# A change to a kernel

A Trainium2 kernel in raw Bass. Each change is traced through the code before it is run; then its result is given, and at the end why.

## The inputs

From the reference program:

~~~python
D_MODEL = 1024
BATCH = 1
SEQ = 256
DEPTH = 2
CHUNK = 64
Q_BLOCK = 128
HEAD_DIM = 64
A_HEADS = 4
B_HEADS = 8
C_HEADS = 8
IDX_HEADS = 4
IDX_DIM = 64
TOPK_MAX = 256
N_BRANCHES = 3
D_FF = 4 * D_MODEL
PLE_DIM = 256
ROPE_THETA = 10000.0
EPS = 1e-6
A_QK = A_HEADS * 2 * HEAD_DIM
A_V = A_HEADS * 2 * HEAD_DIM
A_WIDTH = A_V
B_WIDTH = B_HEADS * HEAD_DIM
C_WIDTH = C_HEADS * HEAD_DIM
IN_SPLITS = (A_QK, A_QK, A_V, B_WIDTH, B_WIDTH, B_WIDTH, C_WIDTH, C_WIDTH, C_WIDTH,
             IDX_HEADS * IDX_DIM, IDX_DIM, IDX_HEADS, N_BRANCHES * D_MODEL)
W_IN_COLS = (2 * A_QK + A_V + 3 * B_WIDTH + 3 * C_WIDTH + IDX_HEADS * IDX_DIM + IDX_DIM
             + IDX_HEADS + N_BRANCHES * D_MODEL)
RET_HEADS = 4
RET_DK = 128
RET_DV = 256
RET_QK = RET_HEADS * RET_DK
RET_V = RET_HEADS * RET_DV
ROPE_BASE = 10000.0
HG_HEADS = 8
HG_DK = 128
HG_DV = 128
HG_K = HG_HEADS * HG_DK
HG_V = HG_HEADS * HG_DV
HG_BLOCK = 16
SWA_HQ = 16
SWA_HKV = 4
SWA_HD = 64
SWA_WINDOW = 128
def setup_inputs(seed=0):
    out = dict(first_inputs(seed))
    for name, value in second_inputs(seed + 1).items():
        if name != "x":
            out[name + "_2"] = value
    return out
def setup_inputs(seed=0):
    import zlib
    import numpy as np
    out = dict(_drawn_inputs(seed))
    spreads = {}
    factors = {'c_q_norm': 4.73,
     'c_k_norm': 4.968,
     'ple_norm': 4.416,
     'hgrn_norm_g_2': 24.697,
     'swa_sinks_2': 31.155}
    for name, (base, spread) in spreads.items():
        noise = np.random.default_rng([zlib.crc32(name.encode()), seed]).standard_normal(out[name].shape)
        drawn = base * np.exp(spread * noise) if base else spread * noise
        out[name] = __import__('jax').numpy.asarray(drawn.astype(out[name].dtype))
    for name, factor in factors.items():
        out[name] = (out[name] * factor).astype(out[name].dtype)
    return out
~~~

## The kernel

This version passes the check below. Parts that the changes do not touch are left out, as marked.

~~~python
import math
from contextlib import ExitStack
import numpy as np
import concourse.bass as bass
from concourse import mybir
F32 = mybir.dt.float32
F32R = mybir.dt.float32r
I32 = mybir.dt.int32
ALU = mybir.AluOpType
ACT = mybir.ActivationFunctionType
AX = mybir.AxisListType.X
P = 128
S = 256
T = S // P
D = 1024
KD = D // P
HD = 64
CH = 64
NB = 512
RAW = 4
SPLIT = 3
KT = 4
TILE = KT * NB
DEPTH = 2
TOPK = 64
IDX_HEADS = 4
# ... lines 27 to 62 left out
    parts["ret_cos"] = by_tile(np.cos(ang))
    parts["ret_sin"] = by_tile(np.sin(ang))
# ... lines 65 to 74 left out
def column_tiles(name, layer, rows, c0, n, role="block", block=None):
    for b, c in enumerate(range(0, n, NB)):
        for r in range(0, rows, KT):
            yield dict(name=name, layer=layer, row=r * P, rows=min(KT, rows - r), col=c0 + c, width=min(NB, n - c),
                       k=r, last=r + KT >= rows, role=role, block=b if block is None else block)
def down_tiles(name, layer, row, rows, j):
    for nb in range(D // NB):
        yield dict(name=name, layer=layer, row=row, rows=rows, col=nb * NB, width=NB, k=0, last=nb == D // NB - 1,
                   first=nb == 0, role="down", block=j, half=nb)
# ... lines 84 to 89 left out
                yield from column_tiles(gate, layer, KD, c, w, "gate", j)
# ... lines 91 to 99 left out
    late = n >= 1 and tiles[n - 1]["block"] == tiles[n]["block"]
# ... lines 101 to 103 left out
        if tiles[n + 1]["block"] != tiles[n]["block"]:
            return tiles[n + 1]
    return None
def schedule():
# ... lines 108 to 140 stand in the diff
        add("turn", src="S0", dst="HT", chunks=KD, gain=("mlp_norm", l))
        add("mlp", use="relu2", tiles=list(ffn_tiles(None, "w_up", "w_down", l, [(c, NB) for c in range(0, 4 * D, NB)], False)))
# ... lines 143 to 146 left out
        add("turn", src="P", dst="YT", chunks=2, gain=None, width=256)
        product("ple", "w_ple_proj", l, 0, D, rows=2, lhs="YT", **({"load": 0} if l == DEPTH - 1 else {}))
# ... lines 149 to 163 stand in the diff
        add("hgrn_finish", layer=l)
        product("gate", "w_in_2", l, 8704 + D, D, lhs="HT")
# ... lines 166 to 191 left out
def build(nc, a, out, const_at):
    stages = schedule()
    with ExitStack() as ctx:
        def sb(name, shape, dt=F32):
            return ctx.enter_context(nc.sbuf_tensor(name, [P] + shape, dt))
        def sem(name):
            return ctx.enter_context(nc.semaphore(name))
# ... lines 199 to 201 left out
        X = sb("x_residual", [T, D])
        HT = [sb(f"h_transposed_{part}", [KD, S], F32R) for part in ("high", "low")]
        YT = [sb(f"y_transposed_{part}", [KD, S], F32R) for part in ("high", "low")]
        RTR = [sb(f"router_{part}", [KD, N_EXPERTS], F32R) for part in ("high", "low")]
        PR = sb("projected", [T, 4096])
        MERGED = sb("merged", [T, D])
        S0 = sb("scratch0", [T, D])
        S1 = sb("scratch1", [T, D])
        S2 = sb("scratch2", [T, D])
# ... lines 211 to 214 left out
        STAT = sb("mean_squares", [32])
        RSTD = sb("rsqrt", [32])
        MHALF = sb("minus_half", [32])
        COS = sb("rope_cos", [T, 32])
        SIN = sb("rope_sin", [T, 32])
        GAINS = sb("gain_columns", [6, KD])
        HG = sb("head_gains", [DEPTH, 5, HD])
        SUBLN = sb("subln_gain", [DEPTH, P])
        HGN = SUBLN
# ... lines 224 to 237 left out
        NEED = sb("ties_needed", [T, 2])
# ... lines 239 to 245 stand in the diff
        SM = S0.rearrange("p t d -> p (t d)").rearrange("p (b i k) -> p b i k", b=2, i=4)
        PRf = PR.rearrange("p t d -> p (t d)")
        S0f, S1f, S2f = (b.rearrange("p t d -> p (t d)") for b in (S0, S1, S2))
        IDXM = PR[:, :, 2304:2560]
        SQ = sb("square_sums", [T])
        ROUTE = PRf[:, 6464:6592].rearrange("p (t i e) -> p t i e", t=T, i=4)
        ROUTER = PRf[:, 6400:6464].rearrange("p (k e) -> p k e", k=KD)
        RT = PRf[:, 6144:6400].rearrange("p (i t e) -> p i t e", i=2, t=T)
# ... lines 254 to 271 left out
        tile_used = sem("tile_used")
# ... lines 273 to 277 left out
        hgn_in = sem("hgrn_gains_loaded")
        lb_in = sem("lower_bounds_loaded")
# ... lines 280 to 283 left out
        dve_evac = sem("product_read_by_vector")
# ... lines 285 to 296 left out
        dve_to_act = sem("vector_to_scalar")
        act_to_dve = sem("scalar_to_vector")
# ... lines 299 to 311 left out
        xh_high = sem("expert_hidden_high_ready")
# ... lines 313 to 318 stand in the diff
        choice_ready = sem("choice_ready")
# ... lines 320 to 325 left out
        class Count:
            def __init__(self):
                self.n = {}
            def of(self, name):
                return self.n.get(name, 0)
            def add(self, name, k=1):
                self.n[name] = self.n.get(name, 0) + k
                return self.n[name]
# ... lines 334 to 338 left out
        def pair_cols(use, n):
            if use == "A":
                return n * P, 512 + n * P, [1024 + n * P] * 2, P
            if use == "C":
# ... lines 343 to 350 stand in the diff
            name, l = gain
            return GAINS[:, ("attn_norm", "mlp_norm", "ple_norm").index(name) * DEPTH + l, k:k + 1]
        J = D_EXP // NB
        h = 0
        for st in stages:
            st["h0"] = h
            if st["kind"] != "experts":
                h += len(st.get("tiles", []))
# ... lines 359 to 364 left out
            return buffer[:, slot, 0:tile["rows"] * tile["width"]].rearrange("p (k c) -> p k c", k=tile["rows"])
        def silus_before(stage):
            return sum(st["tiles"][-1]["block"] + 1 for st in stages if st["kind"] == "mlp" and st["h0"] < stage["h0"])
        static_tiles = [tile for st in stages if st["kind"] != "experts" for tile in st.get("tiles", [])]
        seen = 0
        for st in stages:
# ... lines 371 to 373 left out
        block = ctx.enter_context(nc.Block())
        @block.sync
        def _(sp):
            for h, tile in enumerate(static_tiles):
                if h >= RAW:
                    sp.wait_ge(low_ready, h - RAW + 1)
                src = a[tile["name"]][tile["layer"], tile["row"]:tile["row"] + tile["rows"] * P,
                                      tile["col"]:tile["col"] + tile["width"]].rearrange("(k p) c -> p k c", p=P)
# ... lines 382 to 385 left out
                        tile = st["tiles"][h % (PAIR // 2)]
                        src = a[tile["name"]][tile["layer"], bass.ds(expert, 1), tile["row"]:tile["row"] + tile["rows"] * P,
                                              tile["col"]:tile["col"] + tile["width"]].rearrange("e (k p) c -> p (e k) c", p=P)
# ... lines 389 to 401 left out
        def _(pe):
# ... lines 403 to 405 left out
            def tile_products(h, tile, out_of, lhs, first, last, done=0):
                pe.wait_ge(low_ready, h + 1 + done)
                high, low = tile_view(WH, h % SPLIT, tile), tile_view(WL, h % SPLIT, tile)
                for k in range(tile["rows"]):
                    begin, end = first and k == 0, last and k == tile["rows"] - 1
                    for t in range(len(out_of)):
                        nc.tensor.matmul(out_of[t], lhs(0, k, t), high[:, k], start=begin, stop=False)
                        nc.tensor.matmul(out_of[t], lhs(0, k, t), low[:, k], start=False, stop=False)
                        mm = nc.tensor.matmul(out_of[t], lhs(1, k, t), high[:, k], start=False, stop=end)
                mm.then_inc(tile_used, 1)
            def product(st):
                x = buf[st["lhs"]]
                for n, tile in enumerate(st["tiles"]):
                    if tile["k"] == 0:
                        g = len(history)
                        if g >= 2:
                            na = sum(h[0] for h in history[:g - 1])
                            nd = sum(h[1] for h in history[:g - 1])
                            if na:
                                pe.wait_ge(act_evac, na)
                            if nd:
                                pe.wait_ge(dve_evac, nd)
                        history.append({"copy": (1, 1), "gate": (1, 0)}.get(st["use"], (0, 1)))
                    tile_products(st["h0"] + n, tile, [PS[:, 2 * (g % 2) + t, 0:tile["width"]] for t in range(T)],
                                  lambda part, k, t: x[part][:, tile["k"] + k, t * P:(t + 1) * P],
                                  tile["k"] == 0, tile["last"])
# ... lines 432 to 492 left out
            def sticks(st):
                for n in range(4):
                    z = turn_qk(n * P, 512 + n * P)
                    for h in range(2):
                        rows = slice(h * HD, (h + 1) * HD)
                        nc.tensor.matmul(PS[:, 1 + h, 0:S], z[rows, S:S + P], z[rows, 0:S], start=True, stop=True)
# ... lines 499 to 504 stand in the diff
                        nc.tensor.matmul(PS[:, 5 + h, 0:P], C("later"), lg[:, 0:P], start=True, stop=True)
                        nc.tensor.matmul(PS[:, 5 + h, P:S], C("later"), lg[:, P:S], start=True, stop=False)
# ... lines 507 to 520 left out
            def retention(st):
# ... lines 522 to 597 left out
                tiles = st["tiles"]
                n_blocks = tiles[-1]["block"] + 1
                for n, tile in enumerate(tiles):
                    j, w = tile["block"], tile["width"]
# ... lines 602 to 619 left out
                        tile_products(st["h0"] + n, tile, [PS[:, bank + t, 0:w] for t in range(T)],
                                      lambda part, k, t: HT[part][:, tile["k"] + k, t * P:(t + 1) * P],
                                      tile["k"] == 0, tile["last"])
                        continue
                    if tile["first"]:
                        pe.wait_ge(hid_low, c.add("hid"))
                    tile_products(st["h0"] + n, tile, [PS[:, 4 + 2 * t + tile["half"], :] for t in range(T)],
                                  lambda part, k, t: HIDT[part][:, j % 2, k, t * P:(t + 1) * P],
                                  j == 0, j == n_blocks - 1)
# ... lines 629 to 674 left out
                        for n, tile in enumerate(st["tiles"]):
                            h = STATIC + half * (PAIR // 2) + n
                            j = tile["block"]
# ... lines 678 to 688 left out
                            turned_block = block_to_turn(st["tiles"], n)
# ... lines 690 to 703 left out
                                if tile["first"]:
# ... lines 705 to 719 left out
        def _(act):
# ... lines 721 to 728 left out
            def split_to(n):
                while split[0] < min(n, STATIC):
                    high_part(split[0], static_tiles[split[0]])
                    split[0] += 1
# ... lines 733 to 737 left out
            def setup(st):
# ... lines 739 to 752 left out
                for dst, src in loads:
                    act.dma_start(dst, src, allow_slow_non_contiguous=True).then_inc(const_in, 16)
                assert len(loads) == N_LOADS, len(loads)
                act.wait_ge(dve_to_act, c.add("dve_to_act"))
                nc.scalar.activation(COS.rearrange("p t f -> p (t f)"), COS.rearrange("p t f -> p (t f)"), ACT.Sin)
                nc.scalar.activation(SIN.rearrange("p t f -> p (t f)"), SIN.rearrange("p t f -> p (t f)"), ACT.Sin)
                nc.scalar.activation(LAME.rearrange("p l i -> p (l i)"), LAME.rearrange("p l i -> p (l i)"),
                                     ACT.Exp).then_inc(act_to_dve, 1)
# ... lines 761 to 770 stand in the diff
                act.drain().then_inc(squares, 1)
            def turn(st):
# ... lines 773 to 775 left out
                for b in range(st["chunks"] // 2):
# ... lines 777 to 779 left out
                    else:
                        for k in (2 * b, 2 * b + 1):
# ... lines 782 to 787 stand in the diff
                if "ple" in st:
                    act.dma_start(PR[:, :, 0:256], a["p"][st["ple"], 0].rearrange("(t p) d -> p t d", p=P)).then_inc(ple_in, 16)
                col = st.get("first", 0)
# ... lines 791 to 796 stand in the diff
                    if st["use"] in ("copy", "gate"):
                        act.wait_ge(tile_used, h + 1)
# ... lines 799 to 805 stand in the diff
                if "ple" in st:
                    act.wait_ge(ple_in, 16 * (st["ple"] + 1))
# ... lines 808 to 811 left out
            def pairs(st):
# ... lines 813 to 831 left out
            def sticks(st):
                for n in range(4):
# ... lines 834 to 837 left out
                    nc.scalar.activation(w, z, ACT.Abs, scale=SCALE).then_inc(act_to_dve, 1)
                    act.drain()
# ... lines 840 to 848 stand in the diff
                for n in range(RET_HEADS):
# ... lines 850 to 865 stand in the diff
                nc.scalar.activation(S2f, later, ACT.Exp).then_inc(act_to_dve, 1)
                act.wait_ge(dve_to_act, c.add("dve_to_act"))
                nc.scalar.activation(S1f, up, ACT.Exp, scale=-1.0).then_inc(act_to_dve, 1)
            def hgrn_heads(st):
                for n in range(HG_HEADS):
                    copy_qk()
                    act.wait_ge(dve_to_act, c.add("dve_to_act"))
                    nc.scalar.activation(DEC[:, n % 2], DEC[:, n % 2], ACT.Exp).then_inc(act_to_dve, 1)
            def mlp(st):
                two = st["use"] == "swiglu"
                for n, tile in enumerate(st["tiles"]):
                    h, j, w = st["h0"] + n, tile["block"], tile["width"]
                    turned_block = block_to_turn(st["tiles"], n)
# ... lines 879 to 892 left out
                split_to(st["h0"] + len(st["tiles"]) + SPLIT - 1)
# ... lines 894 to 896 left out
            def experts(st):
# ... lines 898 to 909 left out
                    high_part(STATIC + h, st["tiles"][h])
# ... lines 911 to 913 left out
                with act.Fori(0, passes * (N_EXPERTS // 2)) as i:
                    for half in range(2):
                        m = i * 2 + half
                        for n, tile in enumerate(st["tiles"]):
                            h, j = half * (PAIR // 2) + n, tile["block"]
# ... lines 919 to 923 left out
                            turned_block = block_to_turn(st["tiles"], n)
# ... lines 925 to 930 left out
                            high_part(STATIC + ahead, st["tiles"][ahead % (PAIR // 2)], (i * (PAIR // RAW), i * PAIR))
                            if tile["role"] == "gate" and tile["last"]:
                                act.wait_ge(tile_used, i * PAIR + STATIC + h + 1)
                                nc.scalar.activation(SG2[:, par], PS[:, par], ACT.Silu).then_inc(xsilu_ready, 1)
# ... lines 935 to 942 stand in the diff
                if st["kind"] in run:
# ... lines 944 to 947 left out
        def _(dve):
            c = Count()
            v = nc.vector
            split = [0]
# ... lines 952 to 955 left out
            def split_to(n):
                while split[0] < min(n, STATIC):
                    low_part(split[0], static_tiles[split[0]])
                    split[0] += 1
            def rsqrt(n, width):
                dve.drain()
                v.tensor_scalar(STAT[:, 0:n], STAT[:, 0:n], 1.0 / width, RMS_EPS, ALU.mult, ALU.add).then_inc(sums_ready, 1)
                rsqrts[0] += 1
                dve.wait_ge(rsqrt_ready, rsqrts[0])
            def group_norm(x, t, g, d, work):
                view = lambda b: b.rearrange("p t (g d) -> p t g d", g=g, d=d)
                v.tensor_tensor(work, x, x, ALU.mult)
                dve.drain()
                v.tensor_reduce(STAT[:, 0:t * g].rearrange("p (t g) -> p t g", t=t), view(work), AX, ALU.add)
                rsqrt(t * g, d)
                r = RSTD[:, 0:t * g].rearrange("p (t g) -> p t g", t=t).unsqueeze(3).broadcast_to([P, t, g, d])
                v.tensor_tensor(view(x), view(x), r, ALU.mult)
                dve.drain()
            def rope(x, g, half, cos, sin, w1, w2):
                view = lambda b: b.rearrange("p (g h d) -> p g h d", g=g, h=2, d=half)
                X4, A, B = view(x), view(w1), view(w2)
                cb = cos.unsqueeze(1).unsqueeze(1).broadcast_to([P, g, 2, half])
                sb_ = sin.unsqueeze(1).broadcast_to([P, g, half])
                v.tensor_tensor(A, X4, cb, ALU.mult)
                v.tensor_tensor(B[:, :, 0], X4[:, :, 1], sb_, ALU.mult)
                v.tensor_tensor(B[:, :, 1], X4[:, :, 0], sb_, ALU.mult)
                dve.drain()
                v.tensor_tensor(X4[:, :, 0], A[:, :, 0], B[:, :, 0], ALU.subtract)
                v.tensor_tensor(X4[:, :, 1], A[:, :, 1], B[:, :, 1], ALU.add)
# ... lines 985 to 1023 left out
            def rms_in(st):
# ... lines 1025 to 1029 left out
            def turn(st):
                high, low = buf[st["dst"]]
                for b in range(st["chunks"] // 2):
# ... lines 1033 to 1036 left out
                    else:
                        for k in (2 * b, 2 * b + 1):
                            v.scalar_tensor_tensor(out=low[:, k], in0=PS[:, 4 + b, (k % 2) * S:(k % 2 + 1) * S],
                                                   scalar=gain_col(st["gain"], k), in1=high[:, k].bitcast(F32),
                                                   op0=ALU.mult, op1=ALU.subtract)
# ... lines 1042 to 1050 stand in the diff
                    cs = slice(col, col + w)
                    ps = PS[:, 2 * (g % 2):2 * (g % 2) + 2, 0:w]
                    if use != "gate":
                        dve.wait_ge(tile_used, h + 1)
# ... lines 1055 to 1095 stand in the diff
                    dve.wait_ge(scores_full, m)
                    for h in range(2):
# ... lines 1098 to 1108 left out
            def index_select(st):
# ... lines 1110 to 1208 left out
            def a_finish(st):
# ... lines 1210 to 1216 left out
            def sticks(st):
# ... lines 1218 to 1220 left out
                for n in range(4):
                    z = PS[:, 1:3, 0:384]
                    dve.wait_ge(act_to_dve, c.add("act_to_dve"))
                    v.tensor_scalar(soft, z, SCALE, 0.0, ALU.mult, ALU.max)
                    dve.drain()
                    dve.wait_ge(act_to_dve, c.add("act_to_dve"))
                    v.tensor_tensor(soft, soft, three(S2f[:, 0:768]), ALU.add)
# ... lines 1228 to 1233 stand in the diff
                    dve.wait_ge(act_to_dve, c.add("act_to_dve"))
                    v.tensor_tensor(wts, arg, keep, ALU.mult).then_inc(dve_to_pe, 1)
# ... lines 1236 to 1245 stand in the diff
                    dve.wait_ge(act_to_dve, c.add("act_to_dve"))
# ... lines 1247 to 1251 left out
            def silu_gate(y):
                dve.wait_ge(act_to_dve, c.add("act_to_dve"))
                v.tensor_tensor(y, y, S0[:], ALU.mult)
            def ret_finish(st):
                group_norm(Y, T, 4, S, S1[:])
                silu_gate(Y)
            def hgrn_finish(st):
                group_norm(YH, T, 8, P, S1[:])
                dve.wait_ge(hgn_in, 16 * DEPTH)
                for t in range(T):
                    y = YH[:, t].rearrange("p (g d) -> p g d", g=8)
# ... lines 1263 to 1293 stand in the diff
                v.tensor_tensor(hq, hq, S1[:], ALU.mult).then_inc(dve_to_act, 1)
                dve.wait_ge(act_to_dve, c.add("act_to_dve"))
                v.tensor_tensor(S2[:], S2[:], hk, ALU.mult)
                dve.drain()
                dve.wait_ge(act_to_dve, c.add("act_to_dve"))
# ... lines 1299 to 1303 left out
            def hgrn_heads(st):
                for n in range(HG_HEADS):
# ... lines 1306 to 1324 left out
                    dve.wait_ge(state_used, c.of("state"))
# ... lines 1326 to 1328 left out
                                  PS[:, 7, 0:S].rearrange("p (t d) -> p t d", t=T)).then_inc(dve_to_pe, 1)
# ... lines 1330 to 1336 stand in the diff
                    for h in range(2):
# ... lines 1338 to 1355 left out
                for n, tile in enumerate(st["tiles"]):
                    h, j, w = st["h0"] + n, tile["block"], tile["width"]
                    bank = 2 if two else 2 * (j % 2)
                    turned_block = block_to_turn(st["tiles"], n)
# ... lines 1360 to 1374 left out
                split_to(st["h0"] + len(st["tiles"]) + SPLIT - 1)
# ... lines 1376 to 1430 left out
            def experts(st):
# ... lines 1432 to 1451 left out
                def spread(m, s):
                    dve.wait_ge(spread_full, m * 4 + s + 1)
                    acc = MERGED[:, s // 2, s % 2 * NB:(s % 2 + 1) * NB]
# ... lines 1455 to 1457 left out
                    low_part(STATIC + h, st["tiles"][h])
                gather(0, 0)
                gather(0, 1)
                with dve.Fori(0, passes * (N_EXPERTS // 2)) as i:
                    for half in range(2):
                        m = i * 2 + half
                        for n, tile in enumerate(st["tiles"]):
                            h, j = half * (PAIR // 2) + n, tile["block"]
# ... lines 1466 to 1470 left out
                            turned_block = block_to_turn(st["tiles"], n)
                            if turned_block:
# ... lines 1473 to 1475 left out
                                v.tensor_tensor(flat(HIDT2[1]), PS[:, 4, :], flat(HIDT2[0]).bitcast(F32),
                                                ALU.subtract).then_inc(xh_copied, 1)
                            ahead = h + SPLIT - 1
                            low_part(STATIC + ahead, st["tiles"][ahead % (PAIR // 2)], i * PAIR)
                            if tile["role"] == "up" and tile["last"]:
                                dve.wait_ge(xsilu_ready, m * J + j + 1)
                                dve.wait_ge(tile_used, i * PAIR + STATIC + h + 1)
                                v.tensor_tensor(HID2[:, par], SG2[:, par], PS[:, 2 + par], ALU.mult).then_inc(xh_ready, 1)
                                if j == 1:
                                    choose(m + 1)
# ... lines 1486 to 1495 stand in the diff
                if st["kind"] in run:
# ... lines 1497 to 1525 left out
~~~

## The check

Each version is built for the chip and then run in the instruction-level simulator with its race detector on. The run must end, and the outputs must be finite and agree with the reference within bounds. A version can fail by a data race, a semaphore race, a deadlock, NaN or inf, wrong values, a read of memory that it has not written, or a refusal by the build. The simulator fills memory that was never written with NaN and refuses most reads of bytes that still belong to an earlier tile.

## Change 1, to the kernel above

~~~diff
--- before.py
+++ after.py
@@ -108,33 +108,32 @@
     out = []
     def add(kind, **kw):
         out.append(dict(kind=kind, **kw))
-    def product(use, name, layer, c0, n, rows=KD, **kw):
-        add("product", use=use, tiles=list(column_tiles(name, layer, rows, c0, n)), **kw)
+    def product(use, name, of_layer, c0, n, rows=KD, **kw):
+        add("product", use=use, tiles=list(column_tiles(name, of_layer, rows, c0, n)), **kw)
     add("setup")
     for l in range(DEPTH):
         add("rms_in", gain=("attn_norm", l))
         add("turn", src="S0", dst="HT", chunks=KD, gain=("attn_norm", l))
-        product("copy", "w_in", l, 0, 1536, lhs="HT", first=0)
-        add("qk_norm", layer=l, gain="a", src="P")
+        product("copy", "w_in", l, 0, 1536, lhs="HT", first=0, layer=l, beside={4: "qk_squares a", 5: "qk_sums a"})
+        product("gate", "w_in", l, 4932, D, lhs="HT", gate="G", layer=l,
+                beside={0: "qk_scale a", 1: "qk_gain a", 2: "qk_rope0 a", 3: "qk_rope1 a"})
         add("pairs", use="A", layer=l)
         add("a_finish", layer=l)
-        product("gate", "w_in", l, 4932, D, lhs="HT")
         add("turn", src="Y", dst="YT", chunks=4, gain=None)
-        product("merge", "w_br_a", l, 0, D, rows=4, lhs="YT", first_branch=True)
+        product("merge", "w_br_a", l, 0, D, rows=4, lhs="YT", gate="G", first_branch=True)
         product("copy", "w_in", l, 1536, 1536, lhs="HT", first=0)
-        add("sticks", layer=l)
-        product("gate", "w_in", l, 4932 + D, D, lhs="HT")
+        add("sticks", layer=l, tiles=list(column_tiles("w_in", l, KD, 4932 + D, D)))
         add("turn", src="Y", dst="YT", chunks=4, gain=None)
-        product("merge", "w_br_b", l, 0, D, rows=4, lhs="YT", first_branch=False)
-        product("copy", "w_in", l, 3072, 1860, lhs="HT", first=0)
-        add("qk_norm", layer=l, gain="c", src="P")
-        add("index_prepare", layer=l)
+        product("merge", "w_br_b", l, 0, D, rows=4, lhs="YT", gate="G", first_branch=False)
+        product("copy", "w_in", l, 3072, 1860, lhs="HT", first=0, layer=l,
+                beside={4: "qk_squares c", 5: "qk_sums c", 6: "qk_scale c", 7: "qk_gain c"})
+        product("gate", "w_in", l, 4932 + 2 * D, D, lhs="HT", gate="G", layer=l,
+                beside={0: "qk_rope0 c", 1: "qk_rope1 c", 2: "index_norm", 3: "index_rope"})
         add("pairs", use="I", layer=l)
         add("index_select", layer=l)
         add("pairs", use="C", layer=l)
-        product("gate", "w_in", l, 4932 + 2 * D, D, lhs="HT")
         add("turn", src="Y", dst="YT", chunks=4, gain=None)
-        product("merge", "w_br_c", l, 0, D, rows=4, lhs="YT", first_branch=False)
+        product("merge", "w_br_c", l, 0, D, rows=4, lhs="YT", gate="G", first_branch=False)
         add("turn", src="MERGED", dst="HT", chunks=KD, gain=None)
         product("resid", "w_out", l, 0, D, lhs="HT", alpha=1.0)
         add("rms_in", gain=("mlp_norm", l))
@@ -149,15 +148,14 @@
     add("layer_norm", gain=("ln_in_g_2", "ln_in_b_2", None), n=0)
     for l in range(DEPTH):
         add("turn", src="X", dst="HT", chunks=KD, gain=None)
-        product("copy", "w_in_2", l, 0, 3072, lhs="HT", first=0)
-        add("ret_rotary", layer=l)
-        add("retention")
+        product("copy", "w_in_2", l, 0, 3072, lhs="HT", first=0, layer=l, beside={4: "ret_rotary0", 7: "ret_rotary1"})
+        add("retention", layer=l)
         add("ret_finish")
         product("gate", "w_in_2", l, 8704, D, lhs="HT")
         add("turn", src="Y", dst="YT", chunks=KD, gain=None)
         product("merge", "ret_w_out_2", l, 0, D, lhs="YT", first_branch=True)
-        product("copy", "w_in_2", l, 3072, 4096, lhs="HT", first=0)
-        add("hgrn_forget", layer=l)
+        product("copy", "w_in_2", l, 3072, 4096, lhs="HT", first=0, layer=l,
+                beside={n: f"forget{n - 8}" for n in range(8, 16)})
         add("hgrn_decay")
         add("hgrn_scale")
         add("hgrn_heads")
@@ -239,7 +237,8 @@
         NPASS = sb("passes", [2], I32)
         PS = ctx.enter_context(nc.psum_tensor("banks", [P, 8, NB], F32))
         Y, YH = PR[:, :, 3072:4096], PR[:, :, 0:D]
-        buf = dict(X=X, HT=HT, YT=YT, P=PR, Y=Y, YH=YH, MERGED=MERGED, S0=S0, S1=S1, S2=S2)
+        G = PR[:, :, 2048:3072]
+        buf = dict(X=X, HT=HT, YT=YT, P=PR, Y=Y, YH=YH, G=G, MERGED=MERGED, S0=S0, S1=S1, S2=S2)
         def C(name):
             n, w = const_at[name]
             return CONST[:, n:n + w]
@@ -313,6 +312,7 @@
         hidden_ready = sem("hidden_ready")
         hid_turned = sem("hidden_turned")
         down_read = sem("down_read")
+        stick_gate = sem("stick_gate_read")
         gathered = sem("gathered")
         gathered_high = sem("gathered_high_ready")
         gathered_read = sem("gathered_low_ready")
@@ -343,8 +343,8 @@
                 return n * P, 512 + n * P, [1024 + n * P, 1024 + n * P + HD], HD
             if use == "W":
                 g = n // 2
-                return n * P, 2048 + g * P, [1280 + g * HD] * 2, HD
-            return 1536 + n * P, 2048, None, 0
+                return n * P, 1536 + g * P, [1280 + g * HD] * 2, HD
+            return 1536 + n * P, 3584, None, 0
         N_PAIRS = dict(A=4, C=4, W=8, I=2)
         N_LOADS = 25
         def gain_col(gain, k):
@@ -499,6 +499,12 @@
                         mm = nc.tensor.matmul(PS[:, 1 + h, S:S + P], z[rows, S + P:2 * S], z[rows, P:S],
                                               start=True, stop=True)
                     mm.then_inc(stick_scores, 1)
+                    tile = st["tiles"][n]
+                    if tile["k"] == 0 and c.add("stick_gate") > 1:
+                        pe.wait_ge(stick_gate, c.of("stick_gate") - 1)
+                    tile_products(st["h0"] + n, tile, [PS[:, 3 + t, :] for t in range(T)],
+                                  lambda part, k, t: HT[part][:, tile["k"] + k, t * P:(t + 1) * P],
+                                  tile["k"] == 0, tile["last"])
                     pe.wait_ge(dve_to_pe, c.add("dve_to_pe"))
                     for h in range(2):
                         lg = S1.rearrange("p t d -> p (t d)")[:, h * 384:(h + 1) * 384]
@@ -761,10 +767,6 @@
             def layer_norm(st):
                 if st["n"] == 2 * DEPTH - 1:
                     act.dma_start(ROUTER, a["moe_router_2"][0].rearrange("(k p) e -> p k e", p=P)).then_inc(router_in, 16)
-            def ret_rotary(st):
-                if st["layer"] == 0:
-                    for l in range(DEPTH):
-                        act.dma_start(HGN[:, l], a["hgrn_norm_g_2"][l].partition_broadcast(P)).then_inc(hgn_in, 16)
             def rms_in(st):
                 for t in range(T):
                     i = nc.scalar.activation(S1[:, t], X[:, t], ACT.Square, accum_out=SQ[:, t:t + 1])
@@ -782,6 +784,25 @@
                             i = nc.scalar.activation(dst[:, k], PS[:, 4 + b, (k % 2) * S:(k % 2 + 1) * S], ACT.Copy,
                                                      scale=gain_col(st["gain"], k))
                     i.then_inc(x_high, 1)
+            def beside(st, step):
+                if step.split()[0] in ("qk_squares", "ret_rotary0", "index_norm"):
+                    act.drain().then_inc(act_to_dve, 1)
+                if not step.startswith("forget"):
+                    return
+                k, hf = int(step[6:]), PR[:, :, 1024:2048]
+                if k == 0:
+                    act.wait_ge(dve_to_act, c.add("dve_to_act"))
+                    act.drain()
+                    nc.scalar.activation(hf, hf, ACT.Sigmoid).then_inc(act_to_dve, 1)
+                    if st["layer"] > 0:
+                        for i in range(DEPTH):
+                            act.dma_start(S2[:, i], a["hgrn_lower_bounds_2"][i].partition_broadcast(P)).then_inc(lb_in, 16)
+                if k == 2 and st["layer"] > 0:
+                    act.wait_ge(dve_to_act, c.add("dve_to_act"))
+                    nc.scalar.activation(S2[:, 0], S2[:, 0], ACT.Exp).then_inc(act_to_dve, 1)
+                if k == (3 if st["layer"] == 0 else 7):
+                    act.wait_ge(dve_to_act, c.add("dve_to_act"))
+                    nc.scalar.activation(S0[:], S0[:], ACT.Ln)
             def product(st):
                 if "load" in st:
                     load_rows(st["load"])
@@ -791,6 +812,8 @@
                 for n, tile in enumerate(st["tiles"]):
                     h, w = st["h0"] + n, tile["width"]
                     split_to(h + SPLIT)
+                    if n in st.get("beside", {}):
+                        beside(st, st["beside"][n])
                     if not tile["last"]:
                         continue
                     g = c.add("block") - 1
@@ -799,7 +822,8 @@
                     if st["use"] == "copy":
                         nc.scalar.activation(PR[:, 0, col:col + w], PS[:, 2 * (g % 2), 0:w], ACT.Copy).then_inc(act_evac, 1)
                     if st["use"] == "gate":
-                        nc.scalar.activation(S0[:, :, col:col + w], PS[:, 2 * (g % 2):2 * (g % 2) + 2, 0:w],
+                        nc.scalar.activation(buf[st.get("gate", "S0")][:, :, col:col + w],
+                                             PS[:, 2 * (g % 2):2 * (g % 2) + 2, 0:w],
                                              ACT.Sigmoid).then_inc(act_evac, 1)
                     col += w
                 split_to(st["h0"] + len(st["tiles"]) + SPLIT - 1)
@@ -840,9 +864,19 @@
                     nc.scalar.activation(w, w, ACT.Exp, scale=-1.0)
                     act.drain()
                     nc.scalar.activation(w, w, ACT.Ln, bias=1.0).then_inc(act_to_dve, 1)
+                    split_to(st["h0"] + n + SPLIT)
                     act.wait_ge(dve_to_act, c.add("dve_to_act"))
                     nc.scalar.activation(S0f[:, 768:1536], S0f[:, 768:1536], ACT.Exp).then_inc(act_to_dve, 1)
+                    tile = st["tiles"][n]
+                    if tile["last"]:
+                        act.wait_ge(tile_used, st["h0"] + n + 1)
+                        nc.scalar.activation(G[:, :, tile["block"] * NB:(tile["block"] + 1) * NB], PS[:, 3:5, :],
+                                             ACT.Sigmoid).then_inc(stick_gate, 1)
+                split_to(st["h0"] + len(st["tiles"]) + SPLIT - 1)
             def retention(st):
+                if st["layer"] == 0:
+                    for l in range(DEPTH):
+                        act.dma_start(HGN[:, l], a["hgrn_norm_g_2"][l].partition_broadcast(P)).then_inc(hgn_in, 16)
                 for n in range(RET_HEADS):
                     lg = math.log(1.0 - 2.0 ** (-5.0 - n))
                     nc.scalar.activation(S1f[:, n * 384:(n + 1) * 384], C("dist"), ACT.Exp, scale=lg).then_inc(act_to_dve, 1)
@@ -850,16 +884,6 @@
                     copy_qk()
             def silu_of(first):
                 nc.scalar.activation(S0[:], PR[:, :, first:first + D], ACT.Silu).then_inc(act_to_dve, 1)
-            def hgrn_forget(st):
-                hf = PR[:, :, 1024:2048]
-                nc.scalar.activation(hf, hf, ACT.Sigmoid).then_inc(act_to_dve, 1)
-                if st["layer"] > 0:
-                    for i in range(DEPTH):
-                        act.dma_start(S2[:, i], a["hgrn_lower_bounds_2"][i].partition_broadcast(P)).then_inc(lb_in, 16)
-                    act.wait_ge(dve_to_act, c.add("dve_to_act"))
-                    nc.scalar.activation(S2[:, 0], S2[:, 0], ACT.Exp).then_inc(act_to_dve, 1)
-                act.wait_ge(dve_to_act, c.add("dve_to_act"))
-                nc.scalar.activation(S0[:], S0[:], ACT.Ln)
             def hgrn_scale(st):
                 up, later = PS[:, 0:4].rearrange("p b c -> p (b c)"), PS[:, 4:8].rearrange("p b c -> p (b c)")
                 nc.scalar.activation(S1f, up, ACT.Exp).then_inc(act_to_dve, 1)
@@ -935,8 +959,8 @@
                         act.wait_ge(tile_used, i * PAIR + STATIC + (half + 1) * (PAIR // 2))
                         nc.scalar.activation(YE.rearrange("p b c -> p (b c)"), PS[:, 6:8].rearrange("p b c -> p (b c)"),
                                              ACT.Copy).then_inc(down_read, 1)
-            run = dict(setup=setup, rms_in=rms_in, ret_rotary=ret_rotary, layer_norm=layer_norm, turn=turn, product=product, pairs=pairs, sticks=sticks,
-                       retention=retention, hgrn_forget=hgrn_forget, hgrn_scale=hgrn_scale, hgrn_heads=hgrn_heads,
+            run = dict(setup=setup, rms_in=rms_in, layer_norm=layer_norm, turn=turn, product=product, pairs=pairs, sticks=sticks,
+                       retention=retention, hgrn_scale=hgrn_scale, hgrn_heads=hgrn_heads,
                        mlp=mlp, route=route, experts=experts, ret_finish=lambda st: silu_of(2048),
                        hgrn_finish=lambda st: silu_of(3072), swa_prepare=lambda st: load_rows(st["load"]))
             for n, st in enumerate(stages):
@@ -1042,9 +1066,12 @@
             def product(st):
                 use = st["use"]
                 col = st.get("first", 0)
+                gates = buf[st.get("gate", "S0")]
                 for n, tile in enumerate(st["tiles"]):
                     h, w = st["h0"] + n, tile["width"]
                     split_to(h + SPLIT)
+                    if n in st.get("beside", {}):
+                        beside(st, st["beside"][n])
                     if not tile["last"]:
                         continue
                     g = c.add("block") - 1
@@ -1055,41 +1082,102 @@
                     if use == "copy":
                         v.tensor_copy(PR[:, 1, cs], ps[:, 1]).then_inc(dve_evac, 1)
                     if use == "merge" and st["first_branch"]:
-                        v.tensor_tensor(MERGED[:, :, cs], ps, S0[:, :, cs], ALU.mult).then_inc(dve_evac, 1)
+                        v.tensor_tensor(MERGED[:, :, cs], ps, gates[:, :, cs], ALU.mult).then_inc(dve_evac, 1)
                     elif use in ("merge", "ple"):
-                        v.tensor_tensor(S0[:, :, cs], ps, S0[:, :, cs], ALU.mult).then_inc(dve_evac, 1)
+                        v.tensor_tensor(gates[:, :, cs], ps, gates[:, :, cs], ALU.mult).then_inc(dve_evac, 1)
                         dve.drain()
                         acc = MERGED if use == "merge" else X
-                        v.tensor_tensor(acc[:, :, cs], acc[:, :, cs], S0[:, :, cs], ALU.add)
+                        v.tensor_tensor(acc[:, :, cs], acc[:, :, cs], gates[:, :, cs], ALU.add)
                     if use == "resid":
                         v.scalar_tensor_tensor(out=X[:, :, cs], in0=X[:, :, cs], scalar=st["alpha"], in1=ps,
                                                op0=ALU.mult, op1=ALU.add).then_inc(dve_evac, 1)
                     col += w
                 split_to(st["h0"] + len(st["tiles"]) + SPLIT - 1)
-            def qk_norm(st):
+            def beside(st, step):
+                what, which = (step + " ").split(" ")[:2]
+                if what.startswith("forget"):
+                    return forget(st, int(what[6:]))
                 l = st["layer"]
-                i = 0 if st["gain"] == "a" else 2
-                group_norm(PR[:, :, 0:D], T, 16, HD, S1[:])
-                for k in range(2):
-                    x = PR[:, :, k * 512:(k + 1) * 512].rearrange("p t (g d) -> p t g d", d=HD)
-                    for t in range(T):
-                        gb = HG[:, l, i + k].unsqueeze(1).broadcast_to([P, 8, HD])
-                        v.tensor_tensor(x[:, t], x[:, t], gb, ALU.mult)
-                dve.drain()
-                for t in range(T):
+                hg = 0 if which == "a" else 2
+                QK, ik = PR[:, :, 0:D], PR[:, :, 1792:1856]
+                groups = lambda x: x.rearrange("p t (g d) -> p t g d", d=HD)
+                if what == "qk_squares":
+                    dve.wait_ge(act_to_dve, c.add("act_to_dve"))
+                    dve.drain()
+                    v.tensor_tensor(S1[:], QK, QK, ALU.mult)
+                if what == "qk_sums":
+                    dve.drain()
+                    v.tensor_reduce(STAT[:].rearrange("p (t g) -> p t g", t=T), groups(S1[:]), AX, ALU.add)
+                    rsqrt(T * 16, HD)
+                if what == "qk_scale":
+                    r = RSTD[:].rearrange("p (t g) -> p t g", t=T).unsqueeze(3).broadcast_to([P, T, 16, HD])
+                    v.tensor_tensor(groups(QK), groups(QK), r, ALU.mult)
+                if what == "qk_gain":
+                    dve.drain()
+                    for k in range(2):
+                        for t in range(T):
+                            x = groups(PR[:, :, k * 512:(k + 1) * 512])[:, t]
+                            v.tensor_tensor(x, x, HG[:, l, hg + k].unsqueeze(1).broadcast_to([P, 8, HD]), ALU.mult)
+                if what in ("qk_rope0", "qk_rope1"):
+                    t = int(what[-1])
+                    dve.drain()
                     rope(PR[:, t, 0:D], 16, 32, COS[:, t], SIN[:, t], S1[:, t], S2[:, t])
-            def index_prepare(st):
-                ik = PR[:, :, 1792:1856]
-                group_norm(ik, T, 1, HD, S1[:, :, 0:HD])
-                for t in range(T):
-                    v.tensor_tensor(ik[:, t], ik[:, t], HG[:, st["layer"], 4], ALU.mult)
-                dve.drain()
-                for t in range(T):
-                    rope(PR[:, t, 1536:1856], 5, 32, COS[:, t], SIN[:, t], S1[:, t, 0:320], S2[:, t, 0:320])
-                dve.drain()
-                for i in range(2):
-                    v.tensor_copy(PR[:, :, 2048 + i * HD:2048 + (i + 1) * HD], ik)
-                v.tensor_scalar(PR[:, :, 1856:1860], PR[:, :, 1856:1860], IDX_HEADS ** -0.5, None, ALU.mult)
+                if what in ("ret_rotary0", "ret_rotary1"):
+                    t = int(what[-1])
+                    if t == 0:
+                        dve.wait_ge(act_to_dve, c.add("act_to_dve"))
+                    dve.drain()
+                    rope(PR[:, t, 0:D], 8, 64, C("ret_cos")[:, t * 64:(t + 1) * 64],
+                         C("ret_sin")[:, t * 64:(t + 1) * 64], S1[:, t], S2[:, t])
+                if what == "index_norm":
+                    dve.wait_ge(act_to_dve, c.add("act_to_dve"))
+                    dve.drain()
+                    group_norm(ik, T, 1, HD, S1[:, :, 0:HD])
+                    for t in range(T):
+                        v.tensor_tensor(ik[:, t], ik[:, t], HG[:, l, 4], ALU.mult)
+                if what == "index_rope":
+                    dve.drain()
+                    for t in range(T):
+                        rope(PR[:, t, 1536:1856], 5, 32, COS[:, t], SIN[:, t], S1[:, t, 0:320], S2[:, t, 0:320])
+                    dve.drain()
+                    for i in range(2):
+                        v.tensor_copy(PR[:, :, 3584 + i * HD:3584 + (i + 1) * HD], ik)
+                    v.tensor_scalar(PR[:, :, 1856:1860], PR[:, :, 1856:1860], IDX_HEADS ** -0.5, None, ALU.mult)
+            def forget(st, k):
+                hf = PR[:, :, 1024:2048]
+                if k == 0:
+                    dve.drain().then_inc(dve_to_act, 1)
+                if st["layer"] == 0:
+                    if k == 1:
+                        dve.wait_ge(act_to_dve, c.add("act_to_dve"))
+                        v.tensor_scalar(S0[:], hf, 1e-37, None, ALU.max).then_inc(dve_to_act, 1)
+                    if k == 2:
+                        dve.drain()
+                        v.tensor_scalar(hf, hf, -1.0, 1.0, ALU.mult, ALU.add)
+                    return
+                if k == 1:
+                    dve.wait_ge(lb_in, 16 * DEPTH)
+                    v.tensor_tensor(S2[:, 0], S2[:, 0], S2[:, 1], ALU.subtract).then_inc(dve_to_act, 1)
+                if k == 3:
+                    dve.wait_ge(act_to_dve, c.add("act_to_dve", 2))
+                    v.tensor_scalar(S2[:, 0], S2[:, 0], 1.0, None, ALU.add)
+                    dve.drain()
+                    v.reciprocal(S2[:, 0], S2[:, 0])
+                if k == 4:
+                    dve.drain()
+                    v.tensor_scalar(S2[:, 1], S2[:, 0], -1.0, 1.0, ALU.mult, ALU.add)
+                    dve.drain()
+                    for t in range(T):
+                        v.tensor_tensor(S1[:, t], hf[:, t], S2[:, 1], ALU.mult)
+                if k == 5:
+                    dve.drain()
+                    for t in range(T):
+                        v.tensor_tensor(S0[:, t], S1[:, t], S2[:, 0], ALU.add)
+                if k == 6:
+                    dve.drain()
+                    for t in range(T):
+                        v.tensor_tensor(hf[:, t], S2[:, 1], S1[:, t], ALU.subtract)
+                    v.tensor_scalar(S0[:], S0[:], 1e-37, None, ALU.max).then_inc(dve_to_act, 1)
             def index_pairs():
                 for n in range(2):
                     m = c.add("scores")
@@ -1228,6 +1316,7 @@
                     dve.drain()
                     v.tensor_tensor(logs, soft, keep, ALU.mult).then_inc(dve_to_pe, 1)
                     v.scalar_tensor_tensor(out=arg, in0=z, scalar=SCALE, in1=soft, op0=ALU.mult, op1=ALU.subtract)
+                    split_to(st["h0"] + n + SPLIT)
                     dve.drain()
                     dve.wait_ge(pe_to_dve, c.add("pe_to_dve"))
                     v.tensor_tensor(arg, arg, PS[:, 5:7, 0:384], ALU.subtract).then_inc(dve_to_act, 1)
@@ -1236,10 +1325,7 @@
                     dve.wait_ge(pe_to_dve, c.add("pe_to_dve"))
                     v.tensor_copy(Y[:, :, n * P:(n + 1) * P],
                                   PS[:, 7, 0:S].rearrange("p (t d) -> p t d", t=T)).then_inc(dve_to_pe, 1)
-            def ret_rotary(st):
-                for t in range(T):
-                    rope(PR[:, t, 0:D], 8, 64, C("ret_cos")[:, t * 64:(t + 1) * 64], C("ret_sin")[:, t * 64:(t + 1) * 64],
-                         S1[:, t], S2[:, t])
+                split_to(st["h0"] + len(st["tiles"]) + SPLIT - 1)
             def retention(st):
                 for n in range(RET_HEADS):
                     dve.wait_ge(pe_to_dve, c.add("pe_to_dve"))
@@ -1263,31 +1349,6 @@
                     v.tensor_tensor(y, y, HGN[:, st["layer"]].unsqueeze(1).broadcast_to([P, 8, P]), ALU.mult)
                 dve.drain()
                 silu_gate(YH)
-            def hgrn_forget(st):
-                hf = PR[:, :, 1024:2048]
-                dve.wait_ge(act_to_dve, c.add("act_to_dve"))
-                if st["layer"] == 0:
-                    v.tensor_scalar(S0[:], hf, 1e-37, None, ALU.max).then_inc(dve_to_act, 1)
-                    dve.drain()
-                    v.tensor_scalar(hf, hf, -1.0, 1.0, ALU.mult, ALU.add)
-                    return
-                dve.wait_ge(lb_in, 16 * DEPTH)
-                v.tensor_tensor(S2[:, 0], S2[:, 0], S2[:, 1], ALU.subtract).then_inc(dve_to_act, 1)
-                dve.wait_ge(act_to_dve, c.add("act_to_dve"))
-                v.tensor_scalar(S2[:, 0], S2[:, 0], 1.0, None, ALU.add)
-                dve.drain()
-                v.reciprocal(S2[:, 0], S2[:, 0])
-                dve.drain()
-                v.tensor_scalar(S2[:, 1], S2[:, 0], -1.0, 1.0, ALU.mult, ALU.add)
-                dve.drain()
-                for t in range(T):
-                    v.tensor_tensor(S1[:, t], hf[:, t], S2[:, 1], ALU.mult)
-                dve.drain()
-                for t in range(T):
-                    v.tensor_tensor(S0[:, t], S1[:, t], S2[:, 0], ALU.add)
-                    v.tensor_tensor(hf[:, t], S2[:, 1], S1[:, t], ALU.subtract)
-                dve.drain()
-                v.tensor_scalar(S0[:], S0[:], 1e-37, None, ALU.max).then_inc(dve_to_act, 1)
             def hgrn_scale(st):
                 hq, hk = PR[:, :, 0:D], PR[:, :, D:2 * D]
                 dve.wait_ge(act_to_dve, c.add("act_to_dve"))
@@ -1330,7 +1391,7 @@
             def swa_prepare(st):
                 for g in range(4):
                     for i in range(2):
-                        v.tensor_copy(PR[:, :, 2048 + g * P + i * HD:2048 + g * P + (i + 1) * HD],
+                        v.tensor_copy(PR[:, :, 1536 + g * P + i * HD:1536 + g * P + (i + 1) * HD],
                                       PR[:, :, 1024 + g * HD:1024 + (g + 1) * HD])
             def layer_norm(st):
                 for t in range(T):
@@ -1486,10 +1547,10 @@
                 n_experts = passes * N_EXPERTS
                 for s in range(4):
                     spread(n_experts, s)
-            run = dict(setup=setup, rms_in=rms_in, turn=turn, product=product, qk_norm=qk_norm,
-                       index_prepare=index_prepare, index_select=index_select, pairs=pairs, a_finish=a_finish,
-                       sticks=sticks, ret_rotary=ret_rotary, retention=retention, ret_finish=ret_finish,
-                       hgrn_forget=hgrn_forget, hgrn_scale=hgrn_scale, hgrn_heads=hgrn_heads, hgrn_finish=hgrn_finish,
+            run = dict(setup=setup, rms_in=rms_in, turn=turn, product=product,
+                       index_select=index_select, pairs=pairs, a_finish=a_finish,
+                       sticks=sticks, retention=retention, ret_finish=ret_finish,
+                       hgrn_scale=hgrn_scale, hgrn_heads=hgrn_heads, hgrn_finish=hgrn_finish,
                        swa_prepare=swa_prepare, layer_norm=layer_norm, mlp=mlp, mlp_add=mlp_add, moe_add=moe_add,
                        route=route, experts=experts)
             for n, st in enumerate(stages):
~~~

### Trace

1. Hunks in order.
 - `schedule`: gates A and C move ahead of their pairs and go to `G`. Gate B moves into `sticks` as four tiles. `qk_norm`, `index_prepare`, `ret_rotary` and `hgrn_forget` become `beside` steps keyed by tile number.
 - Buffers: `G = PR[:, :, 2048:3072]`, and new semaphore `stick_gate`.
 - `pair_cols`: W keys go from 2048 to 1536, and the doubled index key from 2048 to 3584.
 - PE `sticks`: gate tiles go into banks 3 and 4.
 - ACT: `beside`, the gate destination, the stick gate sigmoid, and the gain DMA now in `retention`.
 - DVE: `beside`, `forget`, merges reading `gates`, `split_to` in `sticks`, and the moved copies.
 - The `run` dictionaries drop the removed stages.

2. Copy A with its side steps. The width of 1536 is 3 blocks of 2 tiles, n=0..5, ending at n=1, 3, 5. Columns 0:1024 are evacuated by n=3. At n=4 ACT issues `act.drain().then_inc(act_to_dve, 1)` and DVE waits for that count and drains itself, so both rows of QK have landed before `v.tensor_tensor(S1[:], QK, QK, ALU.mult)`. At n=5 a drain precedes the reduce into 32 columns (2 x 16), and `rsqrt` drains and waits for `rsqrt_ready`. At gate n=0 `RSTD[:]` is used. Gain and both ropes each begin with a drain. The order of rsqrt requests per layer (a, c, index) is the old one. This closes.

3. Copy C: 1860 columns make 4 blocks (512, 512, 512, 324) and 8 tiles. Steps 4..7 touch only columns 0:1024, complete at n=3. The index columns 1536:1860 are evacuated at n=7, after the side step of n=7. `index_norm` runs at gate n=2 behind a fresh ACT drain and a DVE drain, so the last block is visible. The step string "index_norm" has no second word, and `(step + " ").split(" ")[:2]` yields "index_norm" and "". This closes.

4. Do the stages that follow still see finished operands? The removed `qk_norm` read `PR[:, 0]`, which ACT evacuates, with no wait printed in its body. A hand-over between stages must therefore sit in the driver loops whose bodies are left out. Its exact form is not visible and the verdict does not rest on it.

5. Gate B in `sticks`: D=1024 gives blocks 0, 0, 1, 1 for n=0..3. PE at n=0 adds to 1, so no wait. At n=2 it adds to 2 and waits `stick_gate` >= 1, which ACT gives at n=1. Layer 1, n=0 waits >= 2, given at n=3 of layer 0. Every wait is met by an earlier ACT increment, and ACT's own wait on `tile_used` at n=1 needs only PE tile 1, issued before the `later` matmuls. ACT issues `split_to(st["h0"] + n + SPLIT)` before it waits for DVE, and DVE splits the same tile before waiting on PE. No cycle.

6. Banks 3 and 4 against the stick banks: scores use 1 and 2, sums 5 and 6, output 7. The gate group keeps its own banks. Could the next `turn`, which writes bank 4, meet ACT's last sigmoid of `PS[:, 3:5, :]`? The last `stick_gate` increment has no printed PE wait before that turn. The chain DVE `Y` copy to PE does not pass that ACT instruction. Only the hand-over of step 4 could order it. The lines are left out, so this stays a risk, not a finding.

7. `forget`: copy 3072..7168 makes 8 blocks and 16 tiles. `hf` (1024:2048) is complete at n=7, and forget0 is n=8.
 - Layer 0: DVE increments at k=0 and k=1; ACT waits at k=0 and k=3. ACT increments once and DVE waits once at k=1.
 - Layer 1: DVE increments at k=0, 1, 6; ACT waits at k=0, 2, 7. ACT increments twice (sigmoid, Exp) and DVE consumes both with `c.add("act_to_dve", 2)`. `lb_in` reaches 32 = 16 * DEPTH.
 - `S1` is read at k=5 and k=6 after drains. `S0` is written at k=5 and clamped at k=6 behind a drain.
 All counts match.

8. Rotary at n=4 and n=7 uses columns 0:1024, complete at n=3, with one ACT increment and one wait. W keys: the copy writes 1536 + g*128, g=0..3, giving 1536:2048, and `pair_cols` reads the same. V ends at 1280 + 256 = 1536. Doubled index key: written at 3584:3712 and read at 3584. `Y` of branch C uses four chunks, 3072:3584. All disjoint.

9. Lifetime of `G`, branch A: the sigmoids write 2048:3072, and A operands take 0:1536 and Y 3072:3584. The merge reads `gates[:, :, cs]` intact. Branch B: operands 0:1536, and the scratch is S0, S1, S2. Intact.

10. Lifetime of `G`, branch C. The order is now gate C into G, pairs I, `index_select`, pairs C, turn, merge C. The unchanged declaration `IDXM = PR[:, :, 2304:2560]` lies inside 2048:3072: it is G columns 256:512 for both token tiles. Its shape, T x 256 keys, is that of a selection result per query and key. Before the change the neighbours were the doubled key at 2048:2176 and IDXM at 2304:2560, and gate C went to S0 only after pairs C. The doubled key was moved out of the way and IDXM was not.

11. Does anything use IDXM between the gate and the merge? The bodies of `index_select` and the C softmax are left out. The buffer's name and shape fit the mask that selection produces and C attention consumes, both within the span where G must live. If so, selection overwrites sigmoid columns 256:512, and `v.tensor_tensor(gates[:, :, cs], ps, gates[:, :, cs], ALU.mult)` at block 0 (cs = 0:512) multiplies branch C by mask values in those 256 columns. No later instruction rewrites the gate before the merge.

12. Is that a race first? The G write is by ACT, and ACT is a strict FIFO per the Trainium skill's PSUM page. DVE's selection follows scores from PE, which follow operand copies queued on ACT behind the sigmoid, if `turn_qk` hands them through ACT as the `copy_qk` calls elsewhere suggest. The overwrite is then ordered, and the stored bytes are written bytes, so neither a race nor an unwritten read is expected. The result would be finite unless the mask holds a huge constant.

13. Weighing: the counts and drains of the side steps hold. The certain-on-every-schedule candidate is the overlap of G with IDXM in branch C, resting on IDXM being the live selection buffer. The bank 4 turn is possible only if the stage hand-over misses ACT. The forecast is a completed run with 256 of 1024 gate columns of branch C wrong in each layer, hence wrong outputs.

Verdict before the run: it gives wrong values (chance of passing: 24 in 100).

### Result

The version produced NaN or inf.

~~~text
NonfiniteError: dt.float32@x_residual_set:[[2048, 128], [1, 1024]]_acted has 131072 nonfinite elements, 100%
~~~

## Trying a fix

Steps 10 and 11 name the fault: `G` at 2048:3072 covers `IDXM` at 2304:2560 while branch C's gate must live. The message reports 131072 nonfinite elements, 100%, under the name of the X view, 1024 wide over 128 partitions, with `_acted`; likely the mask fill reaches `MERGED`, and `w_out` spreads it over every column. Columns 3712:3968 are free.

~~~diff
--- before.py
+++ after.py
@@ -246,5 +246,5 @@
         PRf = PR.rearrange("p t d -> p (t d)")
         S0f, S1f, S2f = (b.rearrange("p t d -> p (t d)") for b in (S0, S1, S2))
-        IDXM = PR[:, :, 2304:2560]
+        IDXM = PR[:, :, 3712:3968]
         SQ = sb("square_sums", [T])
         ROUTE = PRf[:, 6464:6592].rearrange("p (t i e) -> p t i e", t=T, i=4)
~~~

In branch C the operands end at 1860, `G` takes 2048:3072, `Y` takes 3072:3584, the doubled key 3584:3712 and `IDXM` then 3712:3968, inside the 4096 columns, so no printed ranges meet. No count or space total changes. The risks are a left-out scratch view of `PR` inside `G` or above 3712, a left-out use of the mask while `Y` is 1024 wide, and the unseen order at bank 4. Chance of passing: 77 in 100.

The patched version passed the check.

The pass confirms that moving `IDXM` off `G` removes the fault: the patch cures it, adds no ordering and keeps every part of the change; the patched version was not run on a chip. The run does not show what `IDXM` holds. The lines that write and read `IDXM` are left out; that it is written while branch C's gate is live is inferred from the declarations and from this pass. The mask fill, its spread through `MERGED` and the absence of a left-out use of 3712:3968 that clashes with the mask were guesses, and only the last is borne out, as far as the check reaches.

## Why change 1 failed

A region that holds a value from its write to its last read must share no bytes with anything written in between; the code's own fixed column ranges decide this, and ordered writes do not help. Before the change, gate C went to `S0`, and only after `pairs` with use `"C"`, so no gate was live in `IDXM`'s columns while branch C selected. A chip would multiply by the same overwritten gates, so it is harmed too.

The trace in hindsight. Steps 10 and 11 found the overlap. The forecast missed in step 12, "The result would be finite unless the mask holds a huge constant", and step 13 then forecast wrong values in a completed run. That the stored values were of moderate size was assumed. The printed lines do not give them, but the buffer's values stood in for a multiplier, so nonfinite values deserved more than half a sentence.

Step 6 left a risk about bank 4 and the last `stick_gate`. The patched version has the same lines and met no race under the detector; that run was not on a chip.

To carry over. When a gate or other multiplier is moved into a region earlier in the schedule, check every fixed alias of that region used before its read, and ask what magnitude the alias stores before choosing between wrong values and nonfinite ones.
